# A change to a kernel

A Trainium2 kernel in raw Bass. Each change is traced through the code before it is run; then its result is given, and at the end why.

## The inputs

From the reference program:

~~~python
D_MODEL = 1024
BATCH = 1
SEQ = 512
DEPTH = 2
CONF_WIDTH = 512
CONF_KERNEL = 31
SC_WIDTH = 512
SC_KERNEL = 3
MLA_HEADS = 8
QK_NOPE = 64
QK_ROPE = 32
V_HEAD = 64
Q_LORA = 384
KV_LORA = 256
MLA_WIDTH = MLA_HEADS * V_HEAD
ROPE_THETA = 10000.0
Q_BLOCK = 128
N_BRANCH = 3
LN_EPS = 1e-5
RMS_EPS = 1e-6
DEEPNORM_ALPHA = (2 * DEPTH) ** 0.25
DEEPNORM_BETA = (8 * DEPTH) ** -0.25
ADA_SCALE = 0.5
IN_SIZES = (2 * CONF_WIDTH, CONF_WIDTH, 3 * SC_WIDTH, SC_WIDTH, Q_LORA, KV_LORA, QK_ROPE, MLA_WIDTH, N_BRANCH * D_MODEL)
D_IN = 2 * CONF_WIDTH + CONF_WIDTH + 3 * SC_WIDTH + SC_WIDTH + Q_LORA + KV_LORA + QK_ROPE + MLA_WIDTH + N_BRANCH * D_MODEL
CTX_LEN = 256
GRID_W = 64
N_MIXERS = 2
EXPAND = 2
D_INNER = EXPAND * D_MODEL
MLSTM_HEADS = 4
MLSTM_HEAD_DIM = D_INNER // MLSTM_HEADS
CHUNK = 64
CONV_K = 3
FOURIER_GROUPS = 8
FOURIER_GROUP_DIM = D_INNER // FOURIER_GROUPS
N_MLSTM_LAYERS = (DEPTH + 1) // 2
N_FOURIER_LAYERS = DEPTH // 2
EPS = 1e-6
H = MLSTM_HEADS
def setup_inputs(seed=0):
    out = dict(first_inputs(seed))
    for name, value in second_inputs(seed + 1).items():
        if name != "x":
            out[name + "_2"] = value
    return out
def setup_inputs(seed=0):
    import zlib
    import numpy as np
    out = dict(_drawn_inputs(seed))
    spreads = {}
    factors = {'b_ada': 8.0,
     'conv_a_w': 2.808,
     'conv_a_b': 8.0,
     'ln_a_g': 8.0,
     'ln_a_b': 8.0,
     'q_norm_g': 8.0,
     'kv_norm_g': 8.0,
     'w_uq': 8.0,
     'w_ukv': 4.372,
     'w_c_out': 4.558,
     'm_conv_b_2': 3.446,
     'm_b_i_2': 8.0}
    for name, (base, spread) in spreads.items():
        noise = np.random.default_rng([zlib.crc32(name.encode()), seed]).standard_normal(out[name].shape)
        drawn = base * np.exp(spread * noise) if base else spread * noise
        out[name] = __import__('jax').numpy.asarray(drawn.astype(out[name].dtype))
    for name, factor in factors.items():
        out[name] = (out[name] * factor).astype(out[name].dtype)
    return out
~~~

## The kernel

This version passes the check below. Parts that the changes do not touch are left out, as marked.

~~~python
from contextlib import ExitStack
import numpy as np
import concourse.bass as bass
from concourse import mybir
F32 = mybir.dt.float32
F32R = mybir.dt.float32r
I32 = mybir.dt.int32
ACT = mybir.ActivationFunctionType
ALU = mybir.AluOpType
AX = mybir.AxisListType.X
D = 1024
KT = D // 128
S = 512
# ... lines 14 to 31 left out
FG = 8
FD = E2 // FG
# ... lines 34 to 41 left out
ADA_PARTS = 3 * D // S
# ... lines 43 to 66 left out
NVEC = _at
class Count:
# ... lines 69 to 76 left out
    def also(self, *label):
        assert label not in self.at, label
        self.at[label] = self.n
    def when(self, *label):
        return self.known[label] if self.known is not None else 1
def program(nc, io, known):
    ctx = ExitStack()
    with ctx:
        base = (nc.sbuf_base + 63) // 64 * 64
        names = [0]
        def at(offset, shape, dtype=F32):
            names[0] += 1
            return nc.alloc_sbuf_tensor_at(f"t{names[0]}_{offset}", list(shape), dtype, offset=base + offset)
        def sem(name):
            return ctx.enter_context(nc.semaphore(name))
        KB = 1024
        R_H, R_U, R_W = 0, 16 * KB, 48 * KB
        R_ADA, R_L, R_B = 84 * KB, 92 * KB, 122 * KB
        R_T, R_Q, R_V, R_C = 138 * KB, 148 * KB, 180 * KB, 196 * KB
        T = 2 * KB
# ... lines 97 to 124 left out
        ident, mask, ones = (at(R_C + T + 512 * i, [128, 128]) for i in range(3))
        vec = at(R_C + 2 * T, [128, NVEC])
# ... lines 127 to 131 left out
        ada = at(o_small + 384, [128, 5, 3 * KT])
# ... lines 133 to 142 left out
        banks = [ctx.enter_context(nc.psum_tensor(f"bank{i}", [128, 512], F32)) for i in range(8)]
        x_park = nc.dram_tensor("x_park", [KT, 128, S], F32, kind="Internal").ap()
        pe_done, act_done, dve_done = sem("pe_done"), sem("act_done"), sem("dve_done")
        weights_hi, weights_lo = sem("weights_hi"), sem("weights_lo")
# ... lines 147 to 150 left out
        c_landed, vec_landed, consts_landed, pos_landed = (sem(f"{n}_landed") for n in ("c", "vec", "consts", "pos"))
# ... lines 152 to 190 left out
        fyH, fyL = at(84 * KB, [128, 16, S], F32R), at(116 * KB, [128, 16, S], F32R)
# ... lines 192 to 196 left out
        f_yH, f_yL = at(F0 + 8 * KB, [128, 4, 256], F32R), at(F0 + 12 * KB, [128, 4, 256], F32R)
# ... lines 198 to 201 left out
        assert F0 + 24 * KB + 1056 <= R_C + T
        xm_park = nc.dram_tensor("xm_park", [MH, NC, 128, SEQ], F32, kind="Internal").ap()
        xc_park = nc.dram_tensor("xc_park", [MH, NC, 128, S], F32, kind="Internal").ap()
        s_park = nc.dram_tensor("s_park", [MH, 4, 128, SEQ], F32, kind="Internal").ap()
        ctx_landed, dft_landed, mask_landed = sem("ctx_landed"), sem("dft_landed"), sem("mask_landed")
        xm_parked, xc_parked = ([sem(f"{n}_parked{i}") for i in range(2)] for n in ("xm", "xc"))
        s_parked, xc_low = sem("s_parked"), sem("xc_low")
        xm_back, xc_back, s_back = sem("xm_back"), sem("xc_back"), sem("s_back")
        A_STORED = [("x", 0, 0), ("gates", 0), ("x", 0, 1), ("x", 0, 2), ("x", 0, 3)]
        for h in range(MH):
            A_STORED += [("x", h + 1, 0)] if h + 1 < MH else []
            A_STORED += [("q", h, 0), ("q", h, 1), ("k", h, 0), ("k", h, 1)]
            A_STORED += [("gates", h + 1)] + [("x", h + 1, c) for c in (1, 2, 3)] if h + 1 < MH else []
        A_ORDER = [("gates", 0), *(("x", 0, c) for c in range(NC))]
        for h in range(MH):
            more = h + 1 < MH
            queries, keys = [("q", h, 0), ("q", h, 1)], [("k", h, 0), ("k", h, 1)]
            ahead = [("x", h + 1, c) for c in ((1,) if h else (1, 2))] if more else []
            A_ORDER += [("x", h + 1, 0)] if more else []
            A_ORDER += ahead + queries + keys if h == 0 else queries + ahead + keys
            A_ORDER += ([("x", h + 1, 2), ("gates", h + 1), ("x", h + 1, 3)] if h else [("x", 1, 3), ("gates", 1)]) if more else []
        AB = {key: BASE_A + i for i, key in enumerate(A_ORDER)}
        A_SOURCE = [BASE_A + A_STORED.index(key) for key in A_ORDER]
        def B_Z(h): return BASE_B + PER_HEAD_B * h
        def B_W(h): return BASE_B + PER_HEAD_B * h + 8
        def B_FU(g): return BASE_F + (4 * g - 2 if g else 0)
        def B_FZ(g): return BASE_F + 4 * g + (4 if g + 1 < FG else 2)
        B_FO = BASE_F + 4 * FG
        F_BANK = (2, 3, 7)
        PAIR_A, PAIR_B, PAIR_C = (0, 2), (1, 3), (4, 5)
        QUERY_BANK = (PAIR_A, PAIR_B, PAIR_C, PAIR_A)
        KEY_BANK = (PAIR_B, PAIR_A)
        S_BANK = (PAIR_B, PAIR_A)
        def X_BANK(h, c): return (PAIR_A, PAIR_B, PAIR_C, PAIR_A)[c] if h == 0 else PAIR_B if (h, c) == (1, 1) else PAIR_C
# ... lines 236 to 241 stand in the diff
        P, A, Dn = cp.when, ca.when, cd.when
        def V(name, l=0, j=0, n=1):
            return vec[:, VEC[name, l] + j:VEC[name, l] + j + n]
        block = ctx.enter_context(nc.Block())
        def B_QL(l): return PER_LAYER * l
        def B_KVL(l): return PER_LAYER * l + 3
        def B_KR(l): return PER_LAYER * l + 5
        def B_UQ(l): return PER_LAYER * l + 6
        def B_UKV(l): return PER_LAYER * l + 9
        def B_A(l): return PER_LAYER * l + 11
        def B_B(l): return PER_LAYER * l + 19
        def B_AG(l): return PER_LAYER * l + 35
        def B_CG(l): return PER_LAYER * l + 39
        def B_Y(l): return PER_LAYER * l + 43
        def B_O(l): return PER_LAYER * l + 79
        UNITS = [(i, h) for i in range(4) for h in range(HEADS)]
        def units_of(step): return 0 if step == 0 else 1 if step < 23 else 2 if step < 28 else 0
        ADA_PAIR = [[(1, 0, 1), (3, 1, 4)], [(2, 1, 2), (2, 2, 3)]]
        ADA_STEPS = sorted([*range(12), *range(0, 12, 3)])
        ADA_LATE, ADA_FEW, ADA_DENSE = 39, 12, 49
        ADA_AT = ADA_STEPS + [ADA_LATE + m * (ADA_DENSE - ADA_LATE) // ADA_FEW for m in range(ADA_FEW)]
        ADA_AT += [ADA_DENSE + m * 27 // (16 * (ADA_PARTS - 1) - ADA_FEW) for m in range(16 * (ADA_PARTS - 1) - ADA_FEW)]
        ADA_COLUMNS = {15: 0, **{ADA_AT[16 * g + 15] + 3: g for g in range(1, ADA_PARTS)}}
        def ada_block(l, g, n):
            return g * 16 + n if l == 0 else 96 + g * 8 + n // 2
        UKV_BLOCKS = [B_UKV(l) + k for l in range(L1) for k in range(2)]
        def by_head(raw): return raw[:].rearrange("p (h t c) -> p h t c", h=HEADS, t=2)
        @block.sync
        def _(sp):
            def first_ada(k):
                sp.dma_start(ada_first[k][:], io["w_ada"][2 * k:2 * k + 2].rearrange("t p c -> p t c")).then_inc(ada_first_landed[k], 16)
            sp.dma_start(c_in[:], io["c_cols"]).then_inc(c_landed, 16)
            first_ada(1)
            first_ada(3)
            for r in range(RING):
                sp.dma_start(w_raw[r][:], io["blocks"][r]).then_inc(raw_landed[r], 16)
            sp.dma_start(vec[:], io["vectors"]).then_inc(vec_landed, 16)
# ... lines 279 to 292 left out
            def load_block(b, slot):
                sp.wait_ge(weights_lo, b + 1)
# ... lines 295 to 312 left out
            for n, source in enumerate(A_SOURCE):
                b = BASE_A - RING + n
                sp.wait_ge(weights_lo, b + 1)
# ... lines 316 to 319 left out
        @block.gpsimd
        def _(pool):
            def low_part(b, slot):
# ... lines 323 to 326 left out
                low.then_inc(weights_lo, 1)
            def key_value_low(b):
# ... lines 329 to 334 left out
                low.then_inc(weights_lo, 1)
# ... lines 336 to 360 left out
        @block.scalar
        def _(act):
            split = [0]
            def split_to(n):
                while split[0] < min(n, NBLOCKS):
# ... lines 366 to 369 left out
                    elif b >= RING:
                        act.wait_ge(pe_done, P("block", b - RING))
# ... lines 372 to 399 left out
            def u_high(l, j):
                act.wait_ge(dve_done, Dn(l, "u", j))
                if l and j == 0:
                    act.wait_ge(pe_done, P("block", B_Y(l - 1) + 35))
# ... lines 404 to 415 left out
            def norm_std(cols, n, label, tmp=tmp, bank=3):
                act.wait_ge(pe_done, P(*label, "sq", n - 1))
                act.activation(tmp[2][:, 0:cols], banks[bank][:, 0:cols], ACT.Sqrt, bias=eps_rms[:], scale=1.0 / (128 * n))\
# ... lines 419 to 423 left out
            for l in range(L1):
# ... lines 425 to 435 left out
                def evac(dst, bank, label, step, func=ACT.Copy, **kw):
                    act.wait_ge(pe_done, P(*label))
                    act.activation(dst, bank, func, **kw).then_inc(act_done, a(*label))
# ... lines 439 to 636 left out
                for j in range(KT):
# ... lines 638 to 643 left out
                    if l < L1 - 1:
                        continue
# ... lines 646 to 653 left out
                    if j in (5, 6):
                        for i in CONTEXT_PART[j]:
                            norm_high(cH2, i, CTX, ada[:, 3, i:i + 1], ("nc",), ctx_tmp)
# ... lines 657 to 663 left out
                if l == L1 - 1:
                    for i in CONTEXT_PART[7]:
                        norm_high(cH2, i, CTX, ada[:, 3, i:i + 1], ("nc",), ctx_tmp)
# ... lines 667 to 674 left out
            norm_std(S, KT, ("n0",), bank=5)
            for j in range(KT // 2):
                layer_out(L1 - 1, j)
            for j in range(KT):
                norm_high(uH, j, S, ada[:, 2, j:j + 1], ("n0",))
# ... lines 680 to 745 left out
            for h in range(MH):
# ... lines 747 to 786 left out
                if h == MH - 1:
                    act.wait_ge(pe_done, P("gate_k", h, NC - 1))
                    for bank, lo, hi in ((banks[6], 0, CTX), (banks[7], CTX, SEQ)):
                        act.activation(g_in[0:8, lo:hi], bank[64:72, 0:hi - lo], ACT.Copy).then_inc(act_done, a())
                        act.activation(g_z[32:40, lo:hi], bank[96:104, 0:hi - lo], ACT.Copy).then_inc(act_done, a("g_low", lo))
                if more:
# ... lines 793 to 809 left out
                    continue
                for i in range(4):
                    score_out(h, i)
                    if i == 0:
# ... lines 814 to 816 left out
                        act.activation(g_e[0:8, :], g_e[0:8, :], ACT.Ln, bias=ones[0:8, 0:1]).then_inc(act_done, a("g_ln"))
# ... lines 818 to 821 left out
            for h in range(MH):
# ... lines 823 to 830 left out
                def weights_dir(i):
# ... lines 832 to 841 left out
                    ca.also("w_dir", h, i)
# ... lines 843 to 910 left out
            for j in range(KT):
                norm_high(uH, j, S, ada[:, 4, j:j + 1], ("n1",))
# ... lines 913 to 925 left out
            def fz_evac(g):
# ... lines 927 to 930 left out
                for c in range(2):
                    act.wait_ge(pe_done, P("fz", g, c))
                    if g:
                        act.wait_ge(dve_done, Dn("f_yL", g - 1, c))
                    act.activation(f_s[c][:], banks[c][:], ACT.Tanh, scale=0.5).then_inc(act_done, a("fz", g, c))
                    split_to(B_FZ(g) + c + 1 + RING)
            def fy_high(g):
                for c in range(2):
                    act.wait_ge(dve_done, Dn("fy", g, c))
                    act.activation(fyH[:, 2 * g + c, :], f_s[c][:], ACT.Copy, scale=0.5).then_inc(act_done, a("fyH", g, c))
            fu_evac(0)
            fy_evac(0)
            for g in range(FG):
                if g + 1 < FG:
                    fu_evac(g + 1)
                fz_evac(g)
                if g + 1 < FG:
                    fy_evac(g + 1)
                fy_high(g)
            for j in range(KT):
                act.wait_ge(pe_done, P("f_out", j))
# ... lines 952 to 959 left out
        @block.vector
        def _(dve):
# ... lines 962 to 973 left out
            dve.memset(ones[:], 1.0).then_inc(dve_done, d())
# ... lines 975 to 981 left out
            def first_ada_part(part, tiles=KT):
# ... lines 983 to 994 left out
                cd.also("ada_first", part)
            def ada_out(row, bias, first, n, at=0):
                dve.tensor_tensor(ada[:, row, first:first + n], banks[7][:, at + first:at + first + n],
                                  V("b_ada", bias, first, n), ALU.add).then_inc(dve_done, d())
            made = [0]
            def products(block):
                l, at = divmod(block, PER_LAYER)
                while made[0] < 16 * ADA_PARTS * (l + 1):
# ... lines 1003 to 1007 left out
                    _, col, _ = ADA_PAIR[l][which]
# ... lines 1009 to 1044 left out
            def first_half(half):
# ... lines 1046 to 1048 left out
                cd.also("first_out", half)
                wd()
                dve.tensor_scalar(scale1[:, 0, 4 * half:4 * half + 4], ada[:, 0, KT + 4 * half:KT + 4 * half + 4], 1.0, None, ALU.add)\
# ... lines 1052 to 1058 left out
            def norm_scales(row, g):
                wd()
                dve.tensor_scalar(scale1[:, 0, :], ada[:, row, KT:2 * KT], 1.0, None, ALU.add).then_inc(dve_done, d())
# ... lines 1062 to 1084 left out
            def context_parts(js):
                norm_parts(ctx_x, cH2, cL2, js, CTX, lambda i: ada[:, 3, i:i + 1], ("nc",), ctx_tmp)
            def gate_over_alpha(l):
                gate = ada[:, l, 2 * KT:3 * KT]
                wd()
                dve.tensor_scalar(gate, gate, 1.0 / ALPHA, None, ALU.mult).then_inc(dve_done, d())
            def input_scales(l):
                wd()
                dve.tensor_scalar(scale1[:, 1, :], ada[:, l, KT:2 * KT], 1.0, None, ALU.add).then_inc(dve_done, d())
# ... lines 1094 to 1098 left out
                dve.tensor_tensor(scale1[:, 1, :], scale1[:, 1, :], ada[:, l, 0:KT], ALU.add).then_inc(dve_done, d(l, "input_scales"))
# ... lines 1100 to 1104 left out
            def spread_gates(h):
                b = AB["gates", h]
                dve.wait_ge(weights_lo, b + 1)
# ... lines 1108 to 1115 left out
                cd.also("gate_w", h)
            for l in range(L1):
                for j in range(KT + 2 if l == 0 else 0):
# ... lines 1119 to 1125 left out
                    if j < KT:
                        if j >= 3:
                            wd(l, "uL", j - 3)
                        dve.tensor_scalar(tmp[U_TMP[j % 3]][:], x[:, j, :], scale1[:, 0, j:j + 1], ada[:, l, j:j + 1],
# ... lines 1130 to 1165 left out
                if l == 0:
# ... lines 1167 to 1169 left out
                    cd.also("first_gate")
# ... lines 1171 to 1174 left out
                def rotate(dst, bank, *label):
                    wd()
                    dve.tensor_tensor(tmp[3][64:96, :], bank[64:96, :], rope[64:96, :], ALU.mult).then_inc(dve_done, d())
                    dve.tensor_tensor(tmp[4][64:96, :], bank[96:128, :], rope[96:128, :], ALU.mult).then_inc(dve_done, d())
# ... lines 1179 to 1271 left out
                for j in range(NA):
# ... lines 1273 to 1296 left out
                    def mid(j=j):
# ... lines 1298 to 1301 left out
                        cd.also(l, "bsilu", j)
# ... lines 1303 to 1313 left out
                for j in range(NA):
# ... lines 1315 to 1321 left out
                    cd.also(l, "csilu", j)
# ... lines 1323 to 1343 left out
                for j in range(KT):
# ... lines 1345 to 1348 left out
                    if j % 2 == 0:
                        continue
# ... lines 1351 to 1365 left out
                for which, (bias, _, row) in enumerate(ADA_PAIR[l]):
                    ada_out(row, bias, 0, 3 * KT, 3 * KT * which)
                cd.also("ada_out", l)
# ... lines 1369 to 1372 left out
                for j in range(KT):
# ... lines 1374 to 1377 left out
                    dve.scalar_tensor_tensor(x[:, j, :], banks[j % 2][:], ada[:, l, 2 * KT + j:2 * KT + j + 1], held[:, j, :], ALU.mult, ALU.add)\
# ... lines 1379 to 1405 left out
            norm_parts(x, uH, uL, range(KT), S, lambda j: ada[:, 2, j:j + 1], ("n0",), ready=lambda j: (L1 - 1, "y", j))
# ... lines 1407 to 1409 left out
            def conv(h, c, first=0, last=12):
# ... lines 1411 to 1430 left out
                if last == len(order):
                    cd.also("conv", h, c)
# ... lines 1433 to 1444 left out
            for h in range(MH):
# ... lines 1446 to 1459 left out
                for e in range(NC):
                    latents, context = KEY_BANK[e % 2]
                    wa("kcH", h, e)
                    for k, (bank, lo, hi) in enumerate(((banks[latents], CTX, SEQ), (banks[context], 0, CTX))):
                        dve.scalar_tensor_tensor(kL[:, e, lo:hi], bank[:, 0:hi - lo], DH ** -0.5, kH[:, e, lo:hi].bitcast(F32),
# ... lines 1465 to 1482 left out
            for bank, lo, hi in ((banks[6], 0, CTX), (banks[7], CTX, SEQ)):
                wa("g_low", lo)
                dve.scalar_tensor_tensor(g_in[0:8, lo:hi], bank[0:8, 0:hi - lo], V("m_b_i")[0:8, :], g_in[0:8, lo:hi],
                                         ALU.add, ALU.add).then_inc(dve_done, d())
                dve.scalar_tensor_tensor(g_z[0:8, lo:hi], bank[32:40, 0:hi - lo], V("m_b_f")[32:40, :], g_z[32:40, lo:hi],
# ... lines 1488 to 1520 left out
            def diag(h, i):
# ... lines 1522 to 1526 left out
                cd.also("w_diag", h, i)
            def weigh(h, i):
# ... lines 1529 to 1555 left out
                cd.also("p_sum", h, i)
            for h in range(MH):
# ... lines 1558 to 1629 left out
                for j in range(KT):
# ... lines 1631 to 1635 left out
                    dve.scalar_tensor_tensor(x[:, j, :], banks[W_BANK[j % 4]][:], ada[:, 2, 2 * KT + j:2 * KT + j + 1], x[:, j, :],
# ... lines 1637 to 1640 left out
            norm_parts(x, uH, uL, range(KT), S, lambda j: ada[:, 4, j:j + 1], ("n1",))
            def fu_parts(g):
                for c in range(2):
                    wa("f_uH", g, c)
                    low(f_uL[:, c, :], banks[c][:], f_uH[:, c, :], "f_uL", g, c)
            def fy_parts(g):
                for t in range(4):
                    wa("f_yH", g, t)
                    low(f_yL[:, t, :], banks[F_BANK[t % 3]][:, 0:256], f_yH[:, t, :], "f_yYL", g, t)
            def fz_parts(g):
                wa("f_b", g)
                n = HP - 1
                wd()
                dve.tensor_tensor(f_t[:, 0, 0:n], banks[4][:, 0:n], f_b[:, 0:n], ALU.subtract).then_inc(dve_done, d())
                dve.tensor_tensor(f_t[:, 1, 0:n], banks[4][:, 0:n], f_b[:, 0:n], ALU.add).then_inc(dve_done, d())
                wd()
                for k in range(2):
                    dve.tensor_copy(f_t[:, k, n:S], f_t[:, 1 - k, 1:n - 1][:, ::-1]).then_inc(dve_done, d())
                wd()
                dve.tensor_copy(f_t[0:1, 1, 0:n], banks[6][0:1, 0:n]).then_inc(dve_done, d())
                dve.tensor_copy(f_t[0:1, 1, n:S], banks[6][0:1, 1:n - 1][:, ::-1]).then_inc(dve_done, d("f_sym", g))
                for c in range(2):
                    wa("fz", g, c)
                    twice_sigmoid_times(f_s[c][:], f_s[c][:], banks[c][:], "fz", g, c)
                    wd()
                    dve.tensor_tensor(f_s[c][:], f_s[c][:], f_t[:, c, :], ALU.mult).then_inc(dve_done, d("fy", g, c))
            def fy_low(g):
                for c in range(2):
                    wa("fyH", g, c)
                    low_of(0.5, fyL[:, 2 * g + c, :], f_s[c][:], fyH[:, 2 * g + c, :], "f_yL", g, c)
            fu_parts(0)
            fy_parts(0)
            for g in range(FG):
                if g + 1 < FG:
                    fu_parts(g + 1)
                fz_parts(g)
                if g + 1 < FG:
                    fy_parts(g + 1)
# ... lines 1679 to 1685 stand in the diff
            wd()
            for j in range(KT):
                dve.scalar_tensor_tensor(x[:, j, :], x[:, j, :], V("norm_f", 0, j), f_rstd[:], ALU.mult, ALU.mult)\
                    .then_inc(dve_done, d("out", j))
        @block.tensor
        def _(pe):
            def product(out, wh, wl, xh, xl, start, stop):
                pe.matmul(out, wh, xh, start=start, stop=False)
                pe.matmul(out, wh, xl, start=False, stop=False)
                return pe.matmul(out, wl, xh, start=False, stop=stop)
            def w_at(b, s):
                h, lo = w_hi[b % RING], w_lo[b % RING]
                return h[:, s * 128:(s + 1) * 128], lo[:, s * 128:(s + 1) * 128]
            def chunk(out, tiles, label, ends=()):
                for n, (b, s, xh, xl) in enumerate(tiles):
                    if n == 0 or b != tiles[n - 1][0]:
                        pe.wait_ge(weights_lo, b + 1)
                    wh, wl = w_at(b, s)
                    mm = product(out, wh, wl, xh, xl, n == 0, n == len(tiles) - 1)
                    if b in ends and n + 1 < len(tiles) and tiles[n + 1][0] != b:
                        mm.then_inc(pe_done, p("block", b))
                mm.then_inc(pe_done, p(*label))
                if tiles[-1][0] in ends:
                    cp.also("block", tiles[-1][0])
                for b in ends:
                    pair_columns(b)
            def u_chunk(bank, b, label):
                chunk(bank[:], [(b, k, uH[:, k, :], uL[:, k, :]) for k in range(KT)], label, (b,))
            def first_chunks(out, b, labels, ready, xh=uH, xl=uL, middle=None):
                for k in range(KT):
                    if k == KT // 2 and middle:
                        middle()
                    pe.wait_ge(dve_done, ready(k))
                    for n, bank in enumerate(out):
                        if k == 0:
                            pe.wait_ge(weights_lo, b + n + 1)
                        wh, wl = w_at(b + n, k)
                        mm = product(bank[:], wh, wl, xh[:, k, :], xl[:, k, :], k == 0, k == KT - 1)
                        if k == KT - 1:
                            mm.then_inc(pe_done, p(*labels[n]))
                            cp.also("block", b + n)
            def ada_columns(part, sums, taken):
                for which, acc in enumerate(sums):
                    for j in range(4):
                        o = 24 * which + 4 * part + j
                        mm = pe.matmul(banks[7][:, o:o + 1], acc[:, 128 * j:128 * (j + 1)], ones[:, 0:1], start=True, stop=True)
                mm.then_inc(taken, 1)
            def gate_columns(part):
                pe.wait_ge(dve_done, Dn("first_out", 1))
                pe.wait_ge(dve_done, Dn("ada_first", part))
                ada_columns(part, [tmp[4]], gate_taken)
            def pair_columns(b):
                l, n = divmod(b, PER_LAYER)
                if l < L1 and n in ADA_COLUMNS:
                    g = ADA_PARTS * l + ADA_COLUMNS[n]
                    pe.wait_ge(ada_sums, 16 * (g + 1))
                    if n == 15:
                        pe.wait_ge(dve_done, Dn("ada_out", 0) if l else Dn("first_gate"))
# ... lines 1744 to 1749 stand in the diff
                pe.wait_ge(weights_lo, b + 1)
                for k in range(KT):
                    product(banks[2 + c][:, 0:CTX], *w_at(b, k), cH2[:, k, :], cL2[:, k, :], k == 0, k == KT - 1)
            def norm_sums(js, cols, label, tmp=tmp, bank=3):
                for j in js:
                    pe.wait_ge(act_done, A(*label, "sq", j))
                    tile = sq_t[j % 3] if tmp is sq_t else tmp[j % 2]
                    pe.matmul(banks[bank][:, 0:cols], ones[:], tile[:, 0:cols], start=(j == 0), stop=(j == KT - 1))\
                        .then_inc(pe_done, p(*label, "sq", j))
            def first_scale(half):
                part, k0 = 2 + half, half * KT // 2
                if half:
                    pe.wait_ge(act_done, A("ada_row", 0))
                for k in range(k0, KT):
                    if k % 2 == 0:
                        pe.wait_ge(ada_first_landed[4 * part + k // 2], 16)
                    mm = pe.matmul(banks[6][0:1, :], c_act[:, k, 0:1], ada_first[4 * part + k // 2][:, k % 2, :],
                                   start=(k == k0), stop=(k == KT - 1))
                mm.then_inc(pe_done, p("ada_row", half))
                pe.wait_ge(dve_done, Dn("ada_first", half))
                for j in range(4):
                    o = 4 * half + j
                    pe.matmul(banks[7][:, o:o + 1], ada_acc[half][0][:, 128 * j:128 * (j + 1)], ones[:, 0:1], start=True, stop=True)
                if half:
                    pe.wait_ge(dve_done, Dn("ada_first", part))
                pe.wait_ge(act_done, A("ada_row", half))
                for j in range(4):
                    o = 4 * part + j
                    if half:
                        pe.matmul(banks[7][:, o:o + 1], tmp[4][:, 128 * j:128 * (j + 1)], ones[:, 0:1], start=True, stop=False)
                    mm = pe.matmul(banks[7][:, o:o + 1], ada_row[0:1, 128 * j:128 * (j + 1)], ones[0:1, 0:1], start=not half, stop=True)
                mm.then_inc(pe_done, p("ada_columns", half))
# ... lines 1782 to 1787 stand in the diff
                if l:
                    u_chunk(banks[4], B_QL(l) + 2, (l, "q_lat", 2))
                pe.wait_ge(act_done, A(l, "q_lat", 1))
                u_chunk(banks[1], B_KVL(l), (l, "kv_lat", 0))
                if l == 0:
                    gate_columns(4)
                for j in range(3):
                    pe.wait_ge(act_done, A(l, "q_lat_sq", j))
                    sum_rows(banks[2], tmp[j % 2][:], 3, j, (l, "q_sq", j))
                pe.wait_ge(act_done, A(l, "q_lat", 0))
                u_chunk(banks[0], B_KVL(l) + 1, (l, "kv_lat", 1))
                if l == 0:
                    gate_columns(5)
                pe.wait_ge(act_done, A(l, "kv_lat", 0))
                u_chunk(banks[1], B_KR(l), (l, "k_rope"))
                pe.wait_ge(act_done, A(l, "q_std"))
                for j in range(2):
                    pe.wait_ge(act_done, A(l, "kv_lat_sq", j))
                    sum_rows(banks[2], tmp[j % 2][:], 2, j, (l, "kv_sq", j))
                pe.wait_ge(dve_done, Dn(l, "qnL", 2))
                for h in range(HEADS):
                    if h >= 4:
                        pe.wait_ge(act_done, A(l, "q", h - 4))
                        pe.wait_ge(dve_done, Dn(l, "q_pe", h - 4))
                    elif h == 2:
                        pe.wait_ge(act_done, A(l, "kv_lat", 1))
                    elif h == 3:
                        pe.wait_ge(dve_done, Dn(l, "k_rope"))
                    tiles = [(B_UQ(l) + (3 * h + k) // 8, (3 * h + k) % 8, qnH[:, k, :], qnL[:, k, :]) for k in range(3)]
                    ends = [B_UQ(l) + i for i in range(3) if 3 * h <= 8 * i + 7 < 3 * h + 3]
                    chunk(banks[Q_BANK[h % 4]][:], tiles, (l, "q", h), ends)
                pe.wait_ge(dve_done, Dn(l, "knL", 1))
                b = B_UKV(l)
                for n in range(HEADS // 2):
# ... lines 1822 to 1825 left out
                    chunk(banks[KV_BANK[n % 2]][:], [(b + k, n, knH[:, k, :], knL[:, k, :]) for k in range(2)], (l, "k", n))
                for t in range(4):
                    pe.wait_ge(act_done, A(l, "v", t - 2) if t >= 2 else A(l, "k", 5 + 2 * t))
                    for k in range(2):
                        vh, vl = (w[(b + k) % RING][:, HEADS * NOPE:] for w in (w_hi, w_lo))
                        xh, xl = knH[:, k, t * 128:(t + 1) * 128], knL[:, k, t * 128:(t + 1) * 128]
                        mm = product(banks[KV_BANK[t % 2]][:], xh, xl, vh, vl, k == 0, k == 1)
                    mm.then_inc(pe_done, p(l, "v", t))
                cp.also("block", b)
                cp.also("block", b + 1)
# ... lines 1836 to 1946 left out
                cp.also(l, "a_mean")
# ... lines 1948 to 1954 left out
                for q in range(4):
# ... lines 1956 to 1959 left out
                    for c in range(2):
                        jj = 2 * q + c
                        for k in range(3):
# ... lines 1963 to 1973 left out
                            chunk(banks[2 + n % 5][:], [(b, 4 * half + i, xh[:, i, :], xl[:, i, :]) for i in range(NA)],
# ... lines 1975 to 1977 left out
                for j in range(2, KT):
                    pe.wait_ge(dve_done, Dn(l, "r", j - 2))
                    chunk(banks[j % 2][:], [(B_O(l) + j, k, mH[:, k, :], mL[:, k, :]) for k in range(KT)], (l, "wo", j), (B_O(l) + j,))
# ... lines 1981 to 1989 left out
            def pair(b, slots, lat, con, bank_pair, label, free, end):
# ... lines 1991 to 1993 left out
                pe.wait_ge(weights_lo, b + 1)
                for n, s in enumerate(slots):
                    wh, wl = w_at(b, s)
                    first, last = n == 0, n == len(slots) - 1
                    product(banks[latents][:], wh, wl, *lat(n), first, last)
                    mm = product(banks[context][:, 0:CTX], wh, wl, *con(n), first, last)
                mm.then_inc(pe_done, p(*label))
                if end:
                    cp.also("block", b)
# ... lines 2003 to 2012 left out
            gates_n = [0]
            def xm(h, c):
                if h == 0:
                    free = [(act_done, A("xm", 0, 0))] if c == 3 else []
                elif h == 1 and c < 3:
                    free = [(act_done, A("xm", *((0, 2), (0, 1), (1, 0))[c]))]
                elif c == 0:
                    free = [(act_done, A("xm", h - 1, 3))]
                elif c == 1 and h > 1:
                    free = [(dve_done, Dn("qcL", h - 1, 2))]
                elif c == 3 and h == 1:
                    free = [(dve_done, Dn("qcL", 0, 2))]
                else:
                    free = [(act_done, A("xm", h, c - 1))]
                pair(AB["x", h, c], range(KT), lambda k: (uH[:, k, :], uL[:, k, :]), lambda k: (cH2[:, k, :], cL2[:, k, :]),
                     X_BANK(h, c), ("xm", h, c), free, True)
            def gate_x(h, c):
                free = [(dve_done, Dn("xmL", h, c))]
                if c == 0:
                    free.append((dve_done, Dn("gate_w", h)))
                gate(GV + c, (xmH[:, CTX:], xmL[:, CTX:]), (xmH[:, 0:CTX], xmL[:, 0:CTX]), ("gate_x", h, c), free)
                if c == 0 and h:
                    cp.also("block", AB["gates", h])
            def gate_q(h, e):
                gate(GQ + e, (qH[:, e, :], qL[:, e, :]), (qcH[:], qcL[:]), ("gate_q", h, e), [(dve_done, Dn("qcL", h, e))])
            def gate_k(h, e):
                gate(GK + e, (kH[:, e, CTX:], kL[:, e, CTX:]), (kH[:, e, 0:CTX], kL[:, e, 0:CTX]), ("gate_k", h, e),
                     [(dve_done, Dn("kL", h, e, 1))])
            def projected(name, h, e, free):
                xcl = lambda k: (xcH[:, k, CTX:], xcL[:, k, CTX:])
                xcc = lambda k: (xcH[:, k, 0:CTX], xcL[:, k, 0:CTX])
                pair(AB[name, h, e // 2], [4 * (e % 2) + k for k in range(NC)], xcl, xcc, QUERY_BANK[e] if name == "q" else KEY_BANK[e % 2],
                     (name, h, e), free, e % 2 == 1)
            pe.wait_ge(act_done, A(L1 - 1, "x_std"))
# ... lines 2047 to 2052 stand in the diff
                    mm = product(banks[c][:], *w_at(AB["x", 0, c], k), uH[:, k, :], uL[:, k, :], k == 0, k == KT - 1)
                    if k == KT - 1:
                        mm.then_inc(pe_done, p("xm", 0, c))
                        cp.also("block", AB["x", 0, c])
            for c in (2, 3):
                xm(0, c)
                gate_x(0, c - 2)
            for h in range(MH):
                more = h + 1 < MH
                if more:
                    xm(h + 1, 0)
                    if h == 0:
                        gate_x(0, 2)
                        xm(1, 1)
                        xm(1, 2)
                gate_x(h, NC - 1)
                b = AB["q", h, 0]
                for k in range(NC):
                    pe.wait_ge(xc_low, NC * h + k + 1)
                    for e in range(3 if h else 2):
                        if k == 0:
                            pe.wait_ge(weights_lo, b + e // 2 + 1)
                            if e == 0:
                                pe.wait_ge(act_done, A("s", h - 1, 3) if h else A("xm", 0, 3))
                            elif e == 1:
                                pe.wait_ge(act_done, A("s", h - 1, 2) if h else A("xm", 1, 1))
                            else:
                                pe.wait_ge(act_done, A("xm", h + 1, 0) if more else A("xm", h, 3))
                        latents, context = QUERY_BANK[e]
                        w = w_at(b + e // 2, 4 * (e % 2) + k)
                        product(banks[latents][:], *w, xcH[:, k, CTX:], xcL[:, k, CTX:], k == 0, k == NC - 1)
                        mm = product(banks[context][:, 0:CTX], *w, xcH[:, k, 0:CTX], xcL[:, k, 0:CTX], k == 0, k == NC - 1)
                        if k == NC - 1:
                            mm.then_inc(pe_done, p("q", h, e))
                            if e == 1:
                                cp.also("block", b)
# ... lines 2089 to 2105 left out
                for i in range(4):
# ... lines 2107 to 2109 left out
                    for k in range(NC):
                        qh, ql = qH[:, k, 128 * i:128 * (i + 1)], qL[:, k, 128 * i:128 * (i + 1)]
                        product(banks[latents][:], qh, ql, kH[:, k, CTX:], kL[:, k, CTX:], k == 0, k == NC - 1)
                        mm = product(banks[context][:, 0:CTX], qh, ql, kH[:, k, 0:CTX], kL[:, k, 0:CTX], k == 0, k == NC - 1)
# ... lines 2114 to 2135 left out
            for h in range(MH):
# ... lines 2137 to 2147 left out
                def turn(i):
                    pe.wait_ge(dve_done, Dn("p_sum", h, i))
                    pe.wait_ge(dve_done, Dn("ptL", h, i - 1) if i else Dn("vL", h, 3))
                    for t in range(6):
                        bank, o = (banks[2], t) if t < 2 else (banks[3], t - 2)
                        mm = pe.transpose(bank[:, 128 * o:128 * (o + 1)], p_sum[:, 128 * t:128 * (t + 1)], ident[:])
                    mm.then_inc(pe_done, p("p_t", h, i))
                def weighted_values(i):
                    pe.wait_ge(dve_done, Dn("ptL", h, i))
                    pe.wait_ge(dve_done, Dn("h_c", h, i - 2) if i >= 2 else Dn("vL", h, 5))
                    for t in range(6):
                        mm = product(banks[4 + i % 2][:], ptH[:, 128 * t:128 * (t + 1)], ptL[:, 128 * t:128 * (t + 1)],
# ... lines 2160 to 2182 left out
                o_chunk(h, 1)
                weighted_values(0)
                turn(1)
                z_chunk(h, 1)
                weighted_values(1)
                turn(2)
                o_chunk(h, 2)
                weighted_values(2)
                turn(3)
                z_chunk(h, 2)
                weighted_values(3)
                o_chunk(h, 3)
                turn_back(0)
                turn_back(1)
                z_chunk(h, 3)
                turn_back(2)
                turn_back(3)
                for c in range(NC):
                    pe.wait_ge(dve_done, Dn("yL", h, c))
                    for j in range(4):
                        b = B_W(h) + j // 2
                        if c == 0:
                            if j < 2:
                                pe.wait_ge(*((dve_done, Dn("z_gate", h, 3)) if j else (act_done, A("o", h, 3))))
                            pe.wait_ge(weights_lo, b + 1)
                        wh, wl = w_at(b, 4 * (j % 2) + c)
                        mm = product(banks[W_BANK[j]][:], wh, wl, yH[:, c, :], yL[:, c, :], c == 0, c == NC - 1)
                        if c == NC - 1:
                            mm.then_inc(pe_done, p("out", h, j))
                            if j % 2:
                                cp.also("block", b)
                for j in range(4, KT):
                    pe.wait_ge(dve_done, Dn("x2", h, j - 4))
                    b = B_W(h) + j // 2
# ... lines 2217 to 2222 stand in the diff
                    u_chunk(banks[c], B_FU(g) + c, ("fu", g, c))
            def st1(g):
                pe.wait_ge(dve_done, Dn("f_uL", g, 1))
                for t in range(4):
                    if g or t >= 3:
                        pe.wait_ge(dve_done, Dn("f_yYL", g, 0) if t == 3 else Dn("f_yYL", g - 1, 3 if t == 0 else t))
                    for k in range(2):
                        mm = product(banks[F_BANK[t % 3]][:, 0:256], f_uH[:, k, 128 * t:128 * (t + 1)], f_uL[:, k, 128 * t:128 * (t + 1)],
                                     dft1H[:, k, :], dft1L[:, k, :], k == 0, k == 1)
                    mm.then_inc(pe_done, p("st1", g, t))
            def st2(g):
                pe.wait_ge(dve_done, Dn("f_yYL", g, 3))
                if g:
                    pe.wait_ge(dve_done, Dn("f_sym", g - 1))
                for bank, part, table in ((4, 0, 0), (5, 1, 4), (6, 1, 0)):
                    for t in range(4):
                        mm = product(banks[bank][:, 0:HP], f_yH[:, t, 128 * part:128 * (part + 1)], f_yL[:, t, 128 * part:128 * (part + 1)],
                                     dft2H[:, table + t, :], dft2L[:, table + t, :], t == 0, t == 3)
                mm.then_inc(pe_done, p("st2", g))
            def fz(g):
                for c in range(2):
                    pe.wait_ge(dve_done, Dn("f_uL", min(g + 1, FG - 1), c))
                    if g + 1 == FG:
                        pe.wait_ge(dve_done, Dn("fz", g - 1, c))
                    u_chunk(banks[c], B_FZ(g) + c, ("fz", g, c))
            first_chunks(banks[0:2], B_FU(0), [("fu", 0, c) for c in range(2)], lambda k: Dn("n1", "uL", k))
            pe.wait_ge(dve_done, Dn("dftL"))
            st1(0)
            for g in range(FG):
                if g + 1 < FG:
                    fu(g + 1)
                st2(g)
# ... lines 2255 to 2266 stand in the diff
    return np.ascontiguousarray(np.asarray(v).reshape(-1, 128).T)
def tiles_of(w):
    k, n = w.shape
    return w.reshape(k // 128, 128, n // 128, 128).transpose(2, 0, 1, 3)
def block_of(tiles):
    b = np.zeros((128, BLK), np.float32)
    for i, t in enumerate(tiles):
        b[:, i * 128:(i + 1) * 128] = t
    return b
def layer_blocks(g, l):
    w = g["w_in"][l]
    sizes = (2 * WA, WA, 3 * WA, WA, QL, KVL, ROPE, WA, 3 * D)
    off = np.concatenate([[0], np.cumsum(sizes)])
    part = {n: w[:, off[i]:off[i + 1]] for i, n in enumerate(("a", "ag", "b", "bg", "q", "kv", "kr", "cg", "mg"))}
    swap = np.r_[ROPE // 2:ROPE, 0:ROPE // 2]
    out = [block_of(t) for t in tiles_of(part["q"])] + [block_of(t) for t in tiles_of(part["kv"])]
    kr = np.zeros((D, 128), np.float32)
    kr[:, 64:96], kr[:, 96:128] = part["kr"], part["kr"][:, swap]
    out += [block_of(t) for t in tiles_of(kr)]
    uq = g["w_uq"][l].reshape(QL, HEADS, NOPE + ROPE)
    uq = np.concatenate([uq, uq[:, :, NOPE:][:, :, swap]], axis=2).reshape(QL, HEADS * 128)
    t = tiles_of(uq).reshape(-1, 128, 128)
    out += [block_of(t[8 * i:8 * i + 8]) for i in range(3)]
    out += [g["w_ukv"][l][:128], g["w_ukv"][l][128:]]
    a = tiles_of(part["a"])
    for j in range(NA):
        out += [block_of(a[NA + j]), block_of(a[j])]
    b, bg = tiles_of(part["b"]), tiles_of(part["bg"])
    for j in range(NA):
        out += [block_of(b[j]), block_of(b[2 * NA + j]), block_of(b[NA + j]), block_of(bg[j])]
    out += [block_of(t) for t in tiles_of(part["ag"])] + [block_of(t) for t in tiles_of(part["cg"])]
    mg = tiles_of(part["mg"])
    ya, yb, yc = (tiles_of(g[n][l]) for n in ("w_a_out", "w_b_out", "w_c_out"))
    for q in range(4):
# ... lines 2301 to 2338 left out
def second_blocks(g):
# ... lines 2340 to 2364 left out
    order = np.concatenate([np.r_[0:128, 128, 255:128:-1] + FD * q for q in range(FG)])
# ... lines 2366 to 2368 left out
    for q in range(FG):
        seq += [u[2 * q + 2], u[2 * q + 3]] if q + 1 < FG else []
# ... lines 2371 to 2391 left out
def layout(inputs):
# ... lines 2393 to 2396 left out
    ada = [w.reshape(KT, 128, ADA_PARTS, S).transpose(2, 0, 1, 3) for w in (*g["w_ada"], *g["w_ada_2"])]
    ada = np.concatenate([a.reshape(-1, 128, S) for a in (ada[0], np.stack([ada[1], ada[3]], axis=1), ada[2])])
    cs = np.stack([g["c"][0], g["c_2"][0], g["c_ctx_2"], g["c"][0]], axis=-1)
    out = {
# ... lines 2401 to 2405 left out
        "w_ada": ada,
# ... lines 2407 to 2411 left out
def kernel(**inputs):
# ... lines 2413 to 2420 left out
    _, counts = build(None)
    nc, _ = build(counts)
    r = run_bass_kernel_spmd(nc, [arrays], core_ids=[0])
    return np.ascontiguousarray(r.results[0]["out"].reshape(D, S).T)[None]
~~~

## The check

Each version is built for the chip and then run in the instruction-level simulator with its race detector on. The run must end, and the outputs must be finite and agree with the reference within bounds. A version can fail by a data race, a semaphore race, a deadlock, NaN or inf, wrong values, a read of memory that it has not written, or a refusal by the build. The simulator fills memory that was never written with NaN and refuses most reads of bytes that still belong to an earlier tile. The race detector takes semaphore waits and drains, with what follows from them, as order. Queue order serves between TensorE's matmuls and transposes, except in the row-tile case below; on another engine it does not order a compute instruction's write after an earlier compute instruction's read, whatever the distance. It also counts as data races, when nothing orders them, two engines on one PSUM bank and 32-partition quadrant, reads included; two matmuls from different row tiles of one tiling mode into one bank and quadrant; and two Pool instructions in which different Q7 cores both read or both write the same 16 partitions, the cores being counted from each operand's start partition. A wait on an engine's compute instruction covers its earlier compute instructions. Most reads of SBUF or PSUM bytes last written under another tensor's name are refused, padding included.

## Change 1, to the kernel above

~~~diff
--- before.py
+++ after.py
@@ -236,6 +236,7 @@
         V_BANK = (6, 7, 2, 3, 6, 7)
         W_BANK = (0, 1, 6, 7)
         GQ, GK, GV = 0, NC, 2 * NC
+        OUT_BANK = (7, 2)
         CONTEXT_PART = {5: range(4), 6: range(4, 6), 7: range(6, KT)}
         cp, ca, cd = (Count(known and known[i]) for i in range(3))
         p, a, d = cp.mark, ca.mark, cd.mark
@@ -1679,7 +1680,7 @@
                 fy_low(g)
             for j in range(KT):
                 wp("f_out", j)
-                dve.scalar_tensor_tensor(x[:, j, :], banks[j % 2][:], ada[:, 4, 2 * KT + j:2 * KT + j + 1], x[:, j, :],
+                dve.scalar_tensor_tensor(x[:, j, :], banks[OUT_BANK[j % 2]][:], ada[:, 4, 2 * KT + j:2 * KT + j + 1], x[:, j, :],
                                          ALU.mult, ALU.add).then_inc(dve_done, d("x3", j))
             wa("nf", "std")
             dve.reciprocal(f_rstd[:], f_rstd[:]).then_inc(dve_done, d())
@@ -1744,6 +1745,9 @@
                     ada_columns(g % ADA_PARTS, ada_acc[g % 2], ada_taken)
             def sum_rows(bank, tile, n, j, label):
                 pe.matmul(bank[:], ones[:], tile, start=(j == 0), stop=(j == n - 1)).then_inc(pe_done, p(*label))
+            def keep_busy(bank, n):
+                for _ in range(n):
+                    pe.matmul(banks[bank][:], ones[:], vec[:, 0:512], start=True, stop=True)
             def context_tile(c):
                 b = AB["x", 0, c]
                 pe.wait_ge(dve_done, Dn("nc", "uL", KT - 1))
@@ -1782,6 +1786,8 @@
             pe.wait_ge(dve_done, Dn("c_act"))
             first_scale(0)
             for l in range(L1):
+                if l:
+                    keep_busy(5, 7)
                 first = [banks[0], banks[1], banks[4]][:2 if l else 3]
                 first_chunks(first, B_QL(l), [(l, "q_lat", j) for j in range(3)],
                              lambda k: Dn(l, "uL", k), middle=(lambda: first_scale(1)) if l == 0 else None)
@@ -2047,6 +2053,7 @@
             context_tile(0)
             context_tile(1)
             norm_sums(range(KT), S, ("n0",), sq_t, 5)
+            keep_busy(7, 7)
             for k in range(KT):
                 pe.wait_ge(dve_done, Dn("n0", "uL", k))
                 for c in range(2):
@@ -2217,6 +2224,7 @@
                     chunk(banks[W_BANK[j % 4]][:], [(b, 4 * (j % 2) + c, yH[:, c, :], yL[:, c, :]) for c in range(NC)], ("out", h, j),
                           (b,) if j % 2 else ())
             norm_sums(range(KT), S, ("n1",), sq_t)
+            keep_busy(7, 7)
             def fu(g):
                 for c in range(2):
                     pe.wait_ge(dve_done, Dn("fz", g - 2, c) if g >= 2 else Dn("f_uL", 0, c))
@@ -2255,12 +2263,24 @@
                 fz(g)
                 if g + 1 < FG:
                     st1(g + 1)
-            pe.wait_ge(dve_done, Dn("f_yL", FG - 1, 1))
+            pe.wait_ge(dve_done, Dn("f_yL", FG - 2, 1))
             for j in range(KT):
                 if j >= 2:
                     pe.wait_ge(dve_done, Dn("x3", j - 2))
                 b = B_FO + 2 * j
-                chunk(banks[j % 2][:], [(b + k // 8, k % 8, fyH[:, k, :], fyL[:, k, :]) for k in range(16)], ("f_out", j), (b, b + 1))
+                if j:
+                    chunk(banks[OUT_BANK[j % 2]][:], [(b + k // 8, k % 8, fyH[:, k, :], fyL[:, k, :]) for k in range(16)], ("f_out", j), (b, b + 1))
+                    continue
+                for k in range(16):
+                    if k % 8 == 0:
+                        pe.wait_ge(weights_lo, b + k // 8 + 1)
+                    if k >= 14:
+                        pe.wait_ge(dve_done, Dn("f_yL", FG - 1, k - 14))
+                    mm = product(banks[OUT_BANK[0]][:], *w_at(b + k // 8, k % 8), fyH[:, k, :], fyL[:, k, :], k == 0, k == 15)
+                    if k == 7:
+                        mm.then_inc(pe_done, p("block", b))
+                mm.then_inc(pe_done, p("f_out", 0))
+                cp.also("block", b + 1)
             norm_sums(range(KT), S, ("nf",), f_s)
     return cp.at, ca.at, cd.at
 def columns(v):
~~~

### Trace

1. Hunks in order.
 - `OUT_BANK = (7, 2)` is a new constant.
 - The DVE residual `x3` reads `banks[OUT_BANK[j % 2]]` instead of `banks[j % 2]`.
 - `keep_busy(bank, n)` issues n matmuls of `ones` with `vec[:, 0:512]` into one bank, with no wait and no increment.
 - It is called as `keep_busy(5, 7)` when l = 1, `keep_busy(7, 7)` after the `n0` sums, and `keep_busy(7, 7)` after the `n1` sums.
 - The final product `f_out` moves to banks 7 and 2. Its opening wait drops from `f_yL` of group 7 to group 6. Trip j = 0 is written out by hand, with waits at k = 14 and 15.

2. Operands of `keep_busy`. `ones` is F32 [128,128] and already serves as stationary operand in `norm_sums`. The moving operand is F32, 512 columns, and the output is 128 x 512 fp32 = 2 KiB, one bank, which the Trainium skill gives as the limit. Is `vec` 512 columns wide? `NVEC = _at` is computed in left-out lines. Visible contributors are five rows of 24 ada biases (120) and, from the input names, 31 taps on 4 tiles for 2 layers (248), besides norms, other taps and biases. A width near or above 512 is plausible but not printed. This stays a residual risk of a shape refusal.

3. Who writes those columns? `sp.dma_start(vec[:], io["vectors"]).then_inc(vec_landed, 16)` fills the whole tensor under its own name. DVE uses `V("b_ada", ...)` in `ada_out`, and before l = 1 PE waits on `Dn("ada_first", part)` and `Dn("first_out", 1)`. The wait on `vec_landed` itself is in left-out lines, but the DVE reads of the same one-DMA tensor need it. `V("norm_f", 0, j)` is still read at the end, so `vec` is not reused. `ones` is memset by DVE and was already read by PE.

4. `keep_busy(5, 7)` at l = 1. Could bank 5 still be read by ACT or DVE from layer 0? The branch chunks use `banks[2 + n % 5]`, so bank 5 is among them. The following `wo` chunk takes `mH[:, k, :], mL[:, k, :]` for all eight k, so those merges, with their bank reads, are behind it; the wait for `mL` itself is left out. The layer's closing normalisation, lines 1981 to 1989, is left out. After it PE does not wait on `uL` until inside `first_chunks`, that is, after `keep_busy`. Are those statistics in bank 5?

5. Evidence on that question. After the layer loop PE waits `A(L1 - 1, "x_std")`, then writes banks 2 and 3 in `context_tile`, then bank 5 in `norm_sums(..., sq_t, 5)`. The wait suggests the statistics lie in one or more of 2, 3 and 5. `norm_sums` writes bank 5 once `A("n0", "sq", 0)` has arrived; a statistic still read from bank 5 for later tiles after that would collide there. The explicit move of `n0` from default bank 3 to bank 5 fits bank 5 being the free one. This is evidence, not closure: a single ACT read of bank 5 before `x_std` is not excluded by the printed lines.

6. `keep_busy(7, 7)` after `n0`. The earlier readers of bank 7 are `ada_out(row, bias, ...)` for l = 1, on DVE. In the DVE program these precede `scalar_tensor_tensor(x[:, j, :], banks[j % 2][:], ada[:, l, ...])` of that layer, whose result leads to the `n0` squares. PE waits for all eight `A("n0", "sq", j)`, and waiting on a later DVE instruction covers the earlier ones. The next bank 7 work is the gate accumulation, which begins with `gate_x(0, 0)` after `xm(0, 2)`. `gates_n = [0]` is set just before, so no gate group is open when the `start=True` matmuls clear the bank's bits. Closed, with the gate's own flags in left-out lines.

7. `keep_busy(7, 7)` after `n1`. `W_BANK = (0, 1, 6, 7)`, so the last `out` chunk, j = 7, is in bank 7 and is read by the DVE residual that forms x tile 7. The `n1` square of tile 7 has to follow that residual, and PE has waited for `sq` 7. The sums are in bank 3, untouched. The next writer of bank 7 is `st1(0)` at t = 2, on the same engine, with `k == 0` as its start. The skill has matmuls complete in program order. Closed.

8. `f_out` into bank 7. `F_BANK = (2, 3, 7)`: `st1(7)` writes 2, 3, 7, 2 for t = 0..3. Could `fy_parts(7)` or the ACT high copies still read bank 7 or 2? `st2(7)` opens with `pe.wait_ge(dve_done, Dn("f_yYL", g, 3))`, the last of the four DVE reads, and each DVE read follows `wa("f_yH", g, t)`, so ACT's copy is done too. `st2` uses 4, 5, 6 and `fz` uses 0, 1. Banks 7 and 2 are therefore idle, and `fz_parts(7)` still running on 0, 1, 4 and 6 does not meet them.

9. The lowered wait. `Dn("f_yL", 6, 1)` covers `fyL` columns 0..13, since `2 * g + c` reaches 13; `wa("fyH", g, c)` before each low part brings `fyH` 0..13 with it. At k = 14 the wait is `f_yL` (7, 0), at k = 15 (7, 1), exactly columns 14 and 15. The trips j >= 1 follow behind those waits in the PE queue.

10. Reuse of banks 7 and 2. j = 0 goes to 7, j = 1 to 2, j = 2 back to 7 after `Dn("x3", 0)`, j = 7 to 2 after `x3` 5. DVE uses the same index after `wp("f_out", j)`. ACT also waits on `P("f_out", j)`; what follows in lines 952 to 959 is left out. A stale `banks[j % 2]` read there cannot be excluded, but DVE already applies gate and addition straight from the bank, so ACT has no evident need of it.

11. Increments of the hand-written trip. The old `chunk` marked `("block", b)` at the eighth product, `("f_out", 0)` at the sixteenth, then `also` for b + 1. The new code does the same at k == 7 and after k = 15. Waits on `weights_lo` are b + 1 at k = 0 and b + 2 at k = 8, as before. The dropped `pair_columns` does nothing here, its guard being `l < L1`. Semaphore numbering is unchanged, and `keep_busy` adds no increments.

12. Is there a cycle? f_out 0 waits on DVE `fy_low(7)`, which waits on ACT `fy_high(7)`, which needs `fz` 7 already issued on PE. The ACT `split_to(B_FZ(7) + c + 1 + RING)` demands at most block B_F + 31, below `B_FO` = B_F + 32. No link returns to f_out.

13. The tail. `norm_sums(..., ("nf",), f_s)` uses bank 3, whose last DVE read, `f_yYL` (7, 1), precedes `st2(7)`. The reuse of `f_s` by the `nf` squares comes after `x3`, hence after `fy_low(7)`. No new overlap.

14. Weighing. The reordered f_out closes on `Dn("f_yYL", g, 3)` and the two waits at k = 14 and 15. The riskiest new access is the unguarded write of bank 5 at l = 1: the `mH`/`mL` operands of `wo` close the branch reads, while the statistics' bank rests on inference. Lesser risks are the width of `vec` and the unseen ACT lines. No printed line shows a fault, so a pass is forecast, with a PSUM conflict as the likeliest alternative.

Verdict before the run: it passes the check (chance of passing: 77 in 100).

### Result

The version passed the check. It also gave the right result on a Trainium2 chip.

## Why change 1 passed

A near version failed with a data race:

~~~text
PsumBankConflict: PSUM bank conflict (core 0): PE WRITE(bank0) and the earlier Activation READ(bank0) both use PSUM bank 0, partitions 0-31, and nothing orders them: the earlier instruction is Activation instruction #1405 and engine PE is only synchronized with Activation instructions through #1403.
Prior Instruction I-4795 : ACT Activation wait:S[dve_done]>=2070 out=[dt.float32@t177_193696_225_set:[[512, 128], [1, 512]]] in=[dt.float32@bank0_set:[[512, 128], [1, 512]], 0, 0.5, 0] func=ActivationFunctionType.Tanh  update:S[act_done]++1
[cut]
~~~

From that version to this one:

~~~diff
--- before.py
+++ after.py
@@ -237,4 +237,5 @@
         W_BANK = (0, 1, 6, 7)
         GQ, GK, GV = 0, NC, 2 * NC
+        OUT_BANK = (7, 2)
         CONTEXT_PART = {5: range(4), 6: range(4, 6), 7: range(6, KT)}
         cp, ca, cd = (Count(known and known[i]) for i in range(3))
@@ -1680,5 +1681,5 @@
             for j in range(KT):
                 wp("f_out", j)
-                dve.scalar_tensor_tensor(x[:, j, :], banks[j % 2][:], ada[:, 4, 2 * KT + j:2 * KT + j + 1], x[:, j, :],
+                dve.scalar_tensor_tensor(x[:, j, :], banks[OUT_BANK[j % 2]][:], ada[:, 4, 2 * KT + j:2 * KT + j + 1], x[:, j, :],
                                          ALU.mult, ALU.add).then_inc(dve_done, d("x3", j))
             wa("nf", "std")
@@ -2269,5 +2270,5 @@
                 b = B_FO + 2 * j
                 if j:
-                    chunk(banks[j % 2][:], [(b + k // 8, k % 8, fyH[:, k, :], fyL[:, k, :]) for k in range(16)], ("f_out", j), (b, b + 1))
+                    chunk(banks[OUT_BANK[j % 2]][:], [(b + k // 8, k % 8, fyH[:, k, :], fyL[:, k, :]) for k in range(16)], ("f_out", j), (b, b + 1))
                     continue
                 for k in range(16):
@@ -2276,5 +2277,5 @@
                     if k >= 14:
                         pe.wait_ge(dve_done, Dn("f_yL", FG - 1, k - 14))
-                    mm = product(banks[0][:], *w_at(b + k // 8, k % 8), fyH[:, k, :], fyL[:, k, :], k == 0, k == 15)
+                    mm = product(banks[OUT_BANK[0]][:], *w_at(b + k // 8, k % 8), fyH[:, k, :], fyL[:, k, :], k == 0, k == 15)
                     if k == 7:
                         mm.then_inc(pe_done, p("block", b))
~~~

The easiest place to break is the early start of `f_out` 0. The opening wait is now `pe.wait_ge(dve_done, Dn("f_yL", FG - 2, 1))`, so PE may begin while group 7's gate products still sit in banks 0 and 1. ACT reads those with `act.activation(f_s[c][:], banks[c][:], ACT.Tanh, scale=0.5)`, and DVE reads them again in `twice_sigmoid_times`. The old wait on group 7 covered both reads.

`OUT_BANK = (7, 2)` keeps it right. Banks 7 and 2 were last filled by `st1(7)`. `st2(7)` already waits for `Dn("f_yYL", g, 3)`, which covers every earlier DVE read, and each of those follows `wa("f_yH", g, t)`. DVE reads the residual from the same `OUT_BANK[j % 2]`. The new `fyH`/`fyL` columns 14 and 15 have their own waits at k = 14 and 15.

The near version differs only in these banks. Its first product wrote `banks[0]`, and the message names PE's write against the Activation read of bank 0, a Tanh with scale 0.5, instruction #1405, with PE synchronized only through #1403. That is the group 7, c = 0 Tanh: c = 0 reads bank 0, and group 6's Tanh comes before the `fyH` copies that the wait on `f_yL` of group 6 already covers. The rule, two engines on one bank and quadrant without order, comes from the check and the PSUM page.

The trace in hindsight. The forecast was right. Steps 8 and 9 decided it: step 8 shows that banks 7 and 2 are idle while group 7 still uses 0 and 1, and step 9 covers the last two columns.

Step 2 is false in "five rows of 24 ada biases (120)". `ada` has five rows, but `ADA_PAIR` gives rows 2 and 3 the same bias index 2. Its indices are 1, 2 and 3, so with a likely index 0 for row 0 there are four, or 96 columns.

Step 14 ranked the bank 5 write as "the riskiest new access"; the near run shows the f_out bank to be the tight place.

Steps 4 and 5 on bank 5, step 2 on the width of `vec`, and step 10 on ACT's part rested on left-out lines. The pass settles these for the check, and the chip run gave the right result.

To carry over. When a wait is lowered so that a product starts before the previous stage has been read out, check which PSUM banks that stage's readers still hold, and that the new banks' last readers are behind a wait PE has already met.
